# A change to a kernel

A Trainium2 kernel in raw Bass. Each change is traced through the code before it is run; then its result is given, and at the end why.

## The inputs

From the reference program:

~~~python
D_MODEL = 1024
BATCH = 1
SEQ = 256
DEPTH = 2
F32 = jnp.float32
RMS_EPS = 1e-6
NEG = -1e30
N_ATTN_HEADS = 8
ATTN_HEAD_DIM = 64
ATTN_WIDTH = N_ATTN_HEADS * ATTN_HEAD_DIM
REL_BUCKETS = 32
REL_MAX_DIST = 1024
SSD_HEADS = 24
SSD_HEAD_DIM = 64
SSD_INNER = SSD_HEADS * SSD_HEAD_DIM
SSD_GROUPS = 4
SSD_STATE = 128
SSD_CONV = 4
SSD_CHUNK = 128
SSD_XBC = SSD_INNER + 2 * SSD_GROUPS * SSD_STATE
SWA_KV_HEADS = 2
SWA_WINDOW = 128
SWA_BLOCK = 128
GDN_HEADS = 12
GDN_HEAD_DIM = 128
GDN_INNER = GDN_HEADS * GDN_HEAD_DIM
GDN_CONV = 4
GDN_CHUNK = 64
MOBA_BLOCK = 256
MOBA_TOPK = 3
MOBA_QBLOCK = 128
FFN_DIM = 2816
FFN_CONV = 3
MIX_WIDTH = SSD_INNER + ATTN_WIDTH
AB_SIZES = (SSD_INNER, SSD_XBC, SSD_HEADS, ATTN_WIDTH, SWA_KV_HEADS * ATTN_HEAD_DIM, SWA_KV_HEADS * ATTN_HEAD_DIM)
AB_COLS = sum(AB_SIZES)
AB_SPLITS = tuple(int(v) for v in np.cumsum(AB_SIZES)[:-1])
CD_COLS = sum(CD_SIZES)
CD_SPLITS = tuple(int(v) for v in np.cumsum(CD_SIZES)[:-1])
~~~

The reference program's inputs, by name, type and shape:

~~~text
x: float32 [1, 256, 1024]
c: float32 [1, 1024]
rel_bias: float32 [32, 8]
norm_w: float32 [2, 4, 1024]
ada_w: float32 [2, 1024, 6144]
ada_b: float32 [2, 6144]
ab_w_in: float32 [1, 1024, 4888]
ab_w_out: float32 [1, 2048, 1024]
ssd_conv_w: float32 [1, 4, 2560]
ssd_conv_b: float32 [1, 2560]
ssd_dt_bias: float32 [1, 24]
ssd_a_log: float32 [1, 24]
ssd_d: float32 [1, 24]
ssd_norm_w: float32 [1, 1536]
swa_sinks: float32 [1, 8]
cd_w_in: float32 [1, 1024, 7704]
cd_w_out: float32 [1, 2048, 1024]
gdn_conv_w: float32 [1, 4, 4608]
gdn_dt_bias: float32 [1, 12]
gdn_a_log: float32 [1, 12]
gdn_norm_w: float32 [1, 128]
ffn_w_up: float32 [2, 1024, 5632]
ffn_conv_w: float32 [2, 3, 5632]
ffn_conv_b: float32 [2, 5632]
ffn_w_down: float32 [2, 2816, 1024]
~~~

## The kernel

This version passes the check below. Parts that the changes do not touch are left out, as marked.

~~~python
from contextlib import ExitStack
import numpy as np
import concourse.bass as bass
from concourse import mybir
F32 = mybir.dt.float32
F32R = mybir.dt.float32r
ACT = mybir.ActivationFunctionType
ALU = mybir.AluOpType
AX = mybir.AxisListType
ds = bass.ds
P = 128
D_MODEL, SEQ = 1024, 256
DT = D_MODEL // P
NB = SEQ // P
# ... lines 15 to 39 left out
PRM, PRM_COLS = {}, 0
for _name, _rows in (("c", 8), ("ada_b", 96), ("norm", 64), ("conv0_w", 80), ("conv0_b", 20), ("ssd_norm", 12),
                     ("conv1_w", 144), ("gdn_norm", 1), ("up_w", 264), ("up_b", 88)):
    PRM[_name] = PRM_COLS
    PRM_COLS += _rows
PRM_G = -(-PRM_COLS // P)
# ... lines 46 to 49 left out
CST, CST_COLS = {}, 0
# ... lines 51 to 53 left out
    CST[_name] = CST_COLS
# ... lines 55 to 90 left out
def build(nc, w_dram, ada_dram, x_dram, prm_dram, row_dram, cst_dram, bucket_dram, rel_dram, scratch, out_dram):
    with ExitStack() as ctx:
        sem = lambda name: ctx.enter_context(nc.semaphore(name))
        cursor = [-(-nc.sbuf_base // 32) * 32]
        def sb(name, shape, dt=F32, at=None):
            size = int(np.prod(shape[1:])) * 4
            off = cursor[0] if at is None else at
            t = nc.alloc_sbuf_tensor_at(name, [P] + list(shape[1:]), dt, offset=off)
            if at is None:
                cursor[0] += -(-size // 32) * 32
            return t
# ... lines 102 to 105 left out
        KB = 1024
# ... lines 107 to 112 left out
        cst = sb("cst", [P, CST_COLS])
        prm = sb("prm", [P, PRM_G * P])
        rows = sb("rows", [P, ROW_COLS])
        mods = sb("mods", [P, 2, 6, DT])
        gain = sb("gain", [P, 2, 4, DT])
        c_cols = sb("c_cols", [P, DT])
        small = sb("small", [P, 34, 48])
        at_hi, at_lo = region(22 * KB), region(22 * KB)
# ... lines 121 to 124 left out
        ada_rows = sb("ada_rows", [P, 2, P], at=extra)
# ... lines 126 to 161 left out
        xs_tok = sb("xs_tok", [P, NB, 1536], at=arena + 20 * KB)
        b_tok = sb("b_tok", [P, SSD_G, P], at=arena + 32 * KB)
        cb = sb("cb", [P, NB, SSD_G, P], at=arena + 48 * KB)
# ... lines 165 to 167 left out
        mmat = sb("mmat", [P, 2, 4, P], at=arena + 68 * KB)
        cexp = sb("cexp", [P, 2, 4, P], at=arena + 72 * KB)
# ... lines 170 to 175 stand in the diff
        group_inv = sb("group_inv", [P, 256], at=arena + 77 * KB)
        y_mix = sb("y_mix", [P, ZT, SEQ], at=arena)
        NS = NB * GH
        v_tok = sb("v_tok", [P, NB, GH, GD], at=arena + 48 * KB)
        k_tok = sb("k_tok", [P, NB, GH, GD], at=arena + 36 * KB)
# ... lines 181 to 200 left out
        PB = [ctx.enter_context(nc.psum_tensor(f"proj{i}", [P, 512], F32)) for i in range(4)]
        AB = [ctx.enter_context(nc.psum_tensor(f"acc{i}", [P, 512], F32)) for i in range(4)]
        BANKS = PB + AB
        ada_ps = AB[3]
        def C(name, a=0, n=None, p0=0, p1=P):
            n = n or 128
            return cst[p0:p1, CST[name] + a:CST[name] + a + n]
# ... lines 208 to 219 left out
        ada_terms, ada_added, mods_read = sem("ada_terms"), sem("ada_added"), sem("mods_read")
# ... lines 221 to 223 left out
        gain_made, g_spread, g_copied = (sem(n) for n in ("gain_made", "g_spread", "g_copied"))
# ... lines 225 to 228 left out
        d_high, d_rows = sem("ssd_high"), sem("ssd_rows")
# ... lines 230 to 248 left out
        g_cum_mm, g_cum, g_tail, g_tot = (sem(n) for n in ("gdn_cum_mm", "gdn_cum", "gdn_tail", "gdn_total"))
        g_decay_mm, g_diff, g_decay, g_gram_mm, g_gram = (
# ... lines 251 to 277 left out
        before = {n: max((m for m in freed if m < n and bank_id(m) == bank_id(n)), default=None) for n in freed}
# ... lines 279 to 296 left out
        def ada_slots(m, count=1):
            if 8 <= m < 16:
                return (ada_first if m < 12 else ada_ssd)[:, m % 4:m % 4 + count], 16
            units_ = next(q for q in ADA_RINGS if m in q)
            size = ADA_RINGS[units_]
# ... lines 302 to 307 stand in the diff
        def S(name, a=0, n=48, p0=0, p1=P):
            names.setdefault(name, len(names))
            assert len(names) <= 34
            return small[p0:p1, names[name], a:a + n]
        NORM_AT = {"y_ms": 0, "y_part": 4, "y_rms": 6, "y_inv": 8, "x_ms": 10, "x_rms": 12, "x_inv": 14, "root_table": 16, "x_part": 17}
        M = lambda name, a, n: S("norm", NORM_AT[name] + a, n)
        def bc(ap, *shape):
            return ap.broadcast_to(list(shape))
# ... lines 316 to 350 left out
        def _(sp):
# ... lines 352 to 379 left out
            sp.dma_start(cst[:, 0:CST_FIRST], cst_dram[:, 0:CST_FIRST]).then_inc(in_landed[1], 16)
# ... lines 381 to 387 left out
            for half in range(2):
                for m in range(12, 16):
                    sp.dma_start(ada_slots(m)[0][:, :, 4 * half:4 * half + 4].rearrange("p o a b -> p o (a b)"),
                                 ada_dram[:, m:m + 1, 4 * half * P:4 * half * P + 4 * P]).then_inc(ada_late if half else ada_early, 16)
# ... lines 392 to 396 left out
            sp.dma_start(cst[:, CST_FIRST:CST_COLS], cst_dram[:, CST_FIRST:CST_COLS]).then_inc(in_landed[5], 16)
# ... lines 398 to 458 left out
            sp.wait_ge(ada_added, 92)
# ... lines 460 to 467 left out
        def _(pe):
            def mm(out, a, b, start=True, stop=True):
                return pe.matmul(out, a, b, start=start, stop=stop, skip_group_check=True)
            def ada_quad(i):
# ... lines 472 to 483 left out
                for k in range(8):
                    if i == 3 and k == 4:
                        landed()
                    for j in range(4):
                        last = mm(quad_rows(i)[32 * j:32 * j + 32, :], bc(c_cols[:, k:k + 1], P, 32), ada_slots(4 * i + j)[0][:, 0, k],
                                  k == 0, k == 7)
# ... lines 490 to 496 stand in the diff
                for q in range(len(ADA_GROUPS[p])):
                    last = mm(bank[:, m + q:m + q + 1], ada_buffer(p)[:, q], C("ones", 0, 1))
                last.then_inc(ada_added, len(ADA_GROUPS[p]))
# ... lines 500 to 503 left out
            def project_first(n, norm):
# ... lines 505 to 509 left out
                for t in range(8):
# ... lines 511 to 513 left out
                    pe.wait_ge(h_rounded, 8 * norm + t + 1)
# ... lines 515 to 520 left out
                    pe.wait_ge(h_ready, 8 * norm + t + 1)
# ... lines 522 to 527 left out
            def turn_dt(layer):
                bank = banks[PARTS[f"dt{layer}"][0]]
                pe.wait_ge(dt_copied, layer + 1)
                for b in range(NB):
                    last = mm(bank[:, SEQ + 24 * b:SEQ + 24 * b + 24], dt_rows[:, b * P:b * P + P], C("ident", 0, 24))
                last.then_inc(dt_turned, 1)
            def project(name, some=None, done=0):
                n0 = PARTS[name][0]
                def step(k, i, j):
                    if isinstance(k, int) and k < done:
# ... lines 538 to 544 stand in the diff
                    for a in range(2):
                        pe.wait_ge(w_split, 8 * i + 2 * n + a + 1)
                        hi, lo, _ = w_half(n, a)
# ... lines 548 to 577 left out
            def accumulate(post, some):
# ... lines 579 to 591 left out
                for k in some:
# ... lines 593 to 609 left out
                    for a in range(2):
                        pe.wait_ge(w_split, 2 * (n0 + k) + a + 1)
                        for b in range(NB):
                            last = products(k, a, b)
                        last.then_inc(w_used, 1)
                    ada_with(name, k)
                    if k == (10 if cnt == MIX_T else 16):
# ... lines 617 to 623 stand in the diff
            def turn_x(norm, b, banks_):
                pe.wait_ge(x_diag, 2 * norm + b + 1)
                for m in banks_:
                    for k in (2 * m, 2 * m + 1):
                        last = mm(acc(k)[:, b * P:b * P + P], x[:, b, k * P:k * P + P], diag[:, b])
                    if b:
                        last.then_inc(x_turned, 1)
# ... lines 631 to 645 left out
            def attention(layer):
# ... lines 647 to 651 left out
                for h in range(AH):
# ... lines 653 to 657 left out
                    mm(AB[h % 3][:, SEQ:SEQ + P], q_[:, P:2 * P], k_[:, 0:P]).then_inc(s_scored, 1)
# ... lines 659 to 726 left out
            def ssd():
# ... lines 728 to 761 left out
                def decay_rows(n):
# ... lines 763 to 765 left out
                    if n in (0, 6):
                        pe.wait_ge(d_rows, b + 1)
                    pick = bc(four[0:64, h0 // 4 + 2 * b:h0 // 4 + 2 * b + 1], 64, P)
                    mm(AB[n % 2][:, :], pick, cum_rows[0:64, b].rearrange("p a b -> p (a b)")).then_inc(d_decay_mm, 1)
# ... lines 770 to 827 left out
            def turn_values(n):
# ... lines 829 to 833 left out
                for q in range(4):
                    b, h = (4 * n + q) // GH, (4 * n + q) % GH
                    last = pe.transpose(AB[(n + 2) % 4][:, q * P:q * P + P], conv1[:, 24 + h, b * P:b * P + P], C("ident"))
                last.then_inc(v_turned, 1)
            def decay_sums():
# ... lines 839 to 854 stand in the diff
                        b, h = (8 * m + q) // GH, (8 * m + q) % GH
                        for j in range(2):
                            t = slice(b * P + j * GC, b * P + j * GC + GC)
# ... lines 858 to 882 left out
            def gdn():
# ... lines 884 to 964 left out
                for n, (g, b) in enumerate(OUT_STEPS):
# ... lines 966 to 970 left out
                    for q in range(4):
                        last = mm(PB[1 + n % 3][:, q * P:q * P + P], o_tok[:, b, 4 * g + q], C("ident", GC, P))
# ... lines 973 to 976 left out
            for g in range(PRM_G):
                last = pe.transpose(PB[g // 4][:, (g % 4) * P:(g % 4 + 1) * P], prm_rows[:, g, :], C("ident"))
            last.then_inc(prm_turned, 1)
# ... lines 980 to 987 stand in the diff
                        last = mm((PB[0], AB[0])[v][0:AH, 0:384], rel[0:33, :], bucket[0:33, v, :])
# ... lines 989 to 996 stand in the diff
            pe.wait_ge(in_landed[5], 16)
            project("q0")
# ... lines 999 to 1056 left out
        def _(act):
            chain = [0]
            def link(ins):
                chain[0] += 1
                ins.then_inc(act_step, 1)
                act.wait_ge(act_step, chain[0])
            def ada_copy(i):
                act.wait_ge(ada_rows_mm, i + 1)
                if i >= 2:
                    act.wait_ge(ada_added, 4 * i - 4)
                act.activation(ada_rows[:, i % 2], quad_rows(i), ACT.Copy).then_inc(ada_copied, 1)
            def round_half(n, a, i=0):
                if n >= UNITS:
                    return
                if a == 0:
                    act.wait_ge(w_landed[n % 4], 16 * i + 16 * (n // 4 + 1))
                if n - 2 in FIRST:
                    act.wait_ge(w_used, 2 * n - 4)
                elif 2 * n + a >= 4 and n not in FIRST:
                    act.wait_ge(w_used, 8 * i + 2 * n + a - 3)
                hi, _, src = w_half(n, a)
                act.activation(hi, src, ACT.Copy).then_inc(w_rounded, 1)
# ... lines 1079 to 1123 left out
            def up(layer):
                base = 2 * FT * layer
                def first(k, i, j, ps):
                    half, s = j % 2, j // 2 % 2
# ... lines 1128 to 1130 left out
                    act.activation((yv if half else yg)[:, s], ps, ACT.Identity, bias=b, scale=w).then_inc(up_first, 1)
                def finish(k, i, j):
# ... lines 1133 to 1137 left out
                    else:
                        act.wait_ge(prod_done, FT * layer + pair + 1)
                        act.nop(nofuse=True)
                        act.activation(a_hi[:, ds(pair, 1), :], prod[:, s:s + 1], ACT.Copy).then_inc(g_rounded, 1)
# ... lines 1142 to 1144 left out
            def gain_rows(post):
                act.wait_ge(g_spread, post + 1)
                for a in range(2):
                    act.activation(G_ROWS[post][:, a], G_BANKS[post][a][:, :], ACT.Copy).then_inc(g_copied, 1)
# ... lines 1149 to 1168 left out
            def mean_squares(norm):
                for b in range(NB):
                    if norm == 0:
                        act.wait_ge(in_landed[2], 16)
                    else:
                        act.wait_ge(x_ready, 3 * norm - 2 + b)
                    w = D_MODEL if norm == 0 or b == 0 else 512
                    act.activation(x_junk[:, b, 0:w], x[:, b, 0:w], ACT.Square, scale=D_MODEL ** -0.5, accum_out=M("x_ms", b, 1)).then_inc(x_sq, 1)
                    act.wait_ge(x_sq, 2 * norm + b + 1)
                    if w == 512:
                        act.wait_ge(x_part, norm)
                    act.activation(M("x_rms", b, 1), M("x_ms", b, 1), ACT.Sqrt, bias=M("x_part", 0, 1) if w == 512 else EPS).then_inc(x_root, 1)
            def pre_norm(norm, first_unit):
                layer, which = norm // 2, norm % 2
                if norm:
# ... lines 1184 to 1195 stand in the diff
                        act.activation(h_hi[:, k], acc(k), ACT.Identity, bias=shift, scale=g).then_inc(h_rounded, 1)
                        act.activation(yr[:, k], acc(k), ACT.Identity, bias=shift, scale=g).then_inc(h_plain, 1)
                    else:
                        act.wait_ge(h_scaled, 4 * norm + k // 4 * 2 + k % 2 + 1)
                        act.activation(h_hi[:, k], yr[:, k], ACT.Copy).then_inc(h_rounded, 1)
                if norm == 0:
                    round_half(1, 0)
                    round_half(1, 1)
            def attention(layer):
                n8 = AH * layer
                act.wait_ge(s_max, layer + 1)
                for h in range(AH):
                    if layer and h == 4:
                        stream("v1", some=(3,))
                        act.wait_ge(w_used, 2 * (PARTS["v1"][0] + 4))
                        for b in range(NB):
                            act.activation(att_v[:, b], V_BANK[b][:, :], ACT.Copy).then_inc(copied, 2)
# ... lines 1213 to 1229 left out
                for h in range(AH):
# ... lines 1231 to 1233 left out
                    act.activation(probs_t[:, h % 4], AB[h % 3][:, 0:384], ACT.Copy).then_inc(s_copied, 1)
# ... lines 1235 to 1245 left out
            def attention_out(layer, t):
                act.wait_ge(s_out, AH * layer + 2 * t + 2)
                act.activation(a_hi[:, 18 + t], O_BANK[t % 2][:, 0:SEQ], ACT.Copy).then_inc(s_rounded, 1)
# ... lines 1249 to 1257 left out
            def copy_z(k, i, j, ps):
                act.activation(zs[:, k], ps, ACT.Copy).then_inc(copied, 1)
# ... lines 1260 to 1265 left out
            def ssd():
                flat = lambda ap: ap.rearrange("p a b -> p (a b)")
                def item(m, dst, width=512):
                    act.wait_ge(d_item_mm, m + 1)
                    act.activation(dst, AB[m % 4][:, 0:width], ACT.Copy).then_inc(d_item, 1)
# ... lines 1271 to 1279 left out
                act.activation(cum_t[0:64].rearrange("p a b -> p (a b)"), PB[2][0:64, P:3 * P], ACT.Copy).then_inc(d_high, 1)
# ... lines 1281 to 1315 left out
                for g in range(SSD_G):
                    stream("out0", some=(2 + g,))
                    act.wait_ge(d_mix, g + 1)
                    act.activation(a_hi[:, 3 * g:3 * g + 3], y_mix[:, 3 * g:3 * g + 3], ACT.Copy).then_inc(d_rounded, 1)
# ... lines 1320 to 1323 left out
            def key_squares(n):
# ... lines 1325 to 1327 left out
                for q in range(4):
                    act.activation(k_junk[:, q], AB[n % 4][:, q * P:q * P + P], ACT.Square,
                                   accum_out=S("k_sum", 4 * n + q, 1)).then_inc(k_sqd, 1)
            def key_root():
# ... lines 1332 to 1337 stand in the diff
                    act.activation(S(f"tot{j}", 0, 24), S(f"tot{j}", 0, 24), ACT.Exp).then_inc(g_tot, 1)
            def decays(n):
                flat = lambda ap: ap.rearrange("p a b -> p (a b)")
                act.wait_ge(g_diff, n + 1)
                act.activation(flat(egc[:, 4 * n:4 * n + 4]), AB[n % 4][:, :], ACT.Exp)
                d_ = flat(dec[:, 4 * n:4 * n + 4])
                act.activation(d_, d_, ACT.Exp).then_inc(g_decay, 1)
            def gdn():
# ... lines 1346 to 1350 left out
                for q in range(4):
                    r = slice(32 * q, 32 * q + 32)
                    act.activation(block_rows[r, :, q], block_inv[r], ACT.Copy).then_inc(b_moved, 1)
                stream("z1", z_to_silu, some=(7,))
                for u, bank in enumerate(BLOCK_BANKS):
# ... lines 1356 to 1358 left out
                    act.activation(dst, src, ACT.Copy).then_inc(b_moved, 1)
                stream("z1", z_to_silu, some=(8,))
                for lv in range(LEVELS):
                    for m in range(3):
                        s8 = slice(8 * m, 8 * m + 8)
                        act.wait_ge(i_y_mm, 3 * lv + m + 1)
                        act.activation(flat(step_y[:, s8]), BANKS[m][:, :], ACT.Copy).then_inc(i_y, 1)
# ... lines 1366 to 1368 left out
                for n, (c, g) in enumerate(SCAN):
# ... lines 1370 to 1376 left out
                    act.activation(o_tok[r, b, 4 * g:4 * g + 4], bank[r, :].rearrange("p (a d) -> p a d", a=4),
                                   ACT.Copy).then_inc(c_o, 1)
# ... lines 1379 to 1381 left out
                for n, (g, b) in enumerate(OUT_STEPS):
# ... lines 1383 to 1385 left out
                    act.activation(a_hi[:, 4 * g:4 * g + 4, b * P:b * P + P], o_t[:, n % 3], ACT.Copy).then_inc(o_rounded, 1)
# ... lines 1387 to 1391 left out
            def values(k, i, j, ps):
                act.activation(v_rows[:, :], ps, ACT.Copy).then_inc(v0_copied, 1)
            def turned_values():
                act.wait_ge(v0_turned, 1)
                act.activation(att_v[:, :, 0:P], banks[PARTS["v0"][0]][:, SEQ:2 * SEQ].rearrange("p (b c) -> p b c", b=NB),
                               ACT.Copy).then_inc(copied, 1)
            def mixer(layer):
                stream(f"dt{layer}", lambda k, i, j, ps: act.activation(dt_rows[:, :], ps, ACT.Copy).then_inc(dt_copied, 1))
                conv(layer)
                query = lambda k, i, j, ps: act.activation(att_q[:, j], backwards(ps), ACT.Copy, scale=AD ** -0.5).then_inc(copied, 1)
# ... lines 1402 to 1439 left out
                stream(f"out{layer}", some=range(2 if layer else 6, MIX_T))
            act.wait_ge(prm_ready, 1)
# ... lines 1442 to 1449 stand in the diff
            pre_norm(1, PARTS["up0"][0])
            ada_copy(11)
            ada_copy(12)
# ... lines 1453 to 1463 left out
        def _(dve):
            chain = [0]
            def link(ins):
                chain[0] += 1
                ins.then_inc(dve_step, 1)
                dve.wait_ge(dve_step, chain[0])
            def fl(ap):
                return ap.rearrange("p a b -> p (a b)")
            def split_half(n, a, i=0):
                if n >= UNITS:
                    return
                hi, lo, src = w_half(n, a)
                dve.wait_ge(w_rounded, 8 * i + 2 * n + a + 1)
                dve.tensor_tensor(lo, src, hi.bitcast(F32), ALU.subtract).then_inc(w_split, 1)
            def ada_term(m, k, i=0):
# ... lines 1479 to 1481 left out
                if k == 0:
                    for q in range(count):
                        dve.wait_ge(ada_landed[(m + q) % 8], 16 * (m // 8) + 8 * i)
                    if p >= 2:
                        dve.wait_ge(ada_added, ADA_GROUPS[p - 2][-1] + 1 + 4 * i)
                    dve.tensor_scalar(dst, w, c_, None, ALU.mult).then_inc(ada_terms, 1)
                else:
                    dve.wait_ge(ada_terms, 8 * p + k + 8 * i)
                    dve.scalar_tensor_tensor(dst, w, c_, dst, ALU.mult, ALU.add).then_inc(ada_terms, 1)
            def stream(name, work=None, after=None, some=None):
                n0, cnt = PARTS[name]
                def step(k, i, j):
# ... lines 1494 to 1515 left out
                    if n in FIRST:
                        for half in halves:
                            half()
                        halves = []
                    if work is not None:
                        work(k, i, j, banks[n][:, 0:SEQ], halves)
                    for half in halves:
# ... lines 1523 to 1532 stand in the diff
                    units(dve, name, step)
                else:
# ... lines 1535 to 1538 left out
            def taps(dst, w, ps, width, done, base, between):
                for s in range(1, width):
# ... lines 1541 to 1544 left out
                    dve.scalar_tensor_tensor(dst(slice(s, SEQ)), ps(slice(0, SEQ - s)), w(width - 1 - s), dst(slice(s, SEQ)),
                                             ALU.mult, ALU.add).then_inc(done, 1)
            def read_dt(layer):
# ... lines 1548 to 1551 left out
                two = lambda t: S(t, 0, 2 * heads).rearrange("p (a b) -> p a b", a=2)
# ... lines 1553 to 1556 left out
                dve.tensor_tensor(two("dtx"), v[:, :, layer * heads:(layer + 1) * heads], b_, ALU.add).then_inc(dt_read, 1)
# ... lines 1558 to 1566 left out
            def up(layer):
                base = 2 * FT * layer
                def work(k, i, j, ps, halves):
                    half, s = j % 2, j // 2 % 2
# ... lines 1571 to 1580 left out
                def after(k, i, j):
                    if j % 2:
                        pair = 2 * i + j // 2
                        dve.wait_ge(g_rounded, FT * layer + pair + 1)
                        dve.tensor_tensor(a_lo[:, ds(pair, 1), :], prod[:, j // 2 % 2:j // 2 % 2 + 1],
                                          a_hi[:, ds(pair, 1), :].bitcast(F32), ALU.subtract).then_inc(g_ready, 1)
                stream(f"up{layer}", work, after)
            def read_mods(a, b, bank):
# ... lines 1589 to 1594 stand in the diff
                w, g = prm[:, c:c + 8], gain[:, layer, which]
                section = {0: 1, 1: 2, 2: 4, 3: 5}[which]
                m = mods[:, layer, section]
                if which % 2 == 0:
                    link(dve.scalar_tensor_tensor(g, m, 1.0, w, ALU.add, ALU.mult))
                else:
                    link(dve.tensor_tensor(g, m, w, ALU.mult))
                dve.sem_inc(gain_made, 1)
# ... lines 1603 to 1613 stand in the diff
                def add(b):
                    dve.wait_ge(y_root, 2 * post + b + 1)
                    link(dve.reciprocal(M("y_inv", b, 1), M("y_rms", b, 1)))
                    dve.wait_ge(y_scaled, 4 * post + 2 * b + 2)
                    for c in (slice(0, D_MODEL),) if b == 0 else (slice(0, 512), slice(512, D_MODEL)):
                        dve.scalar_tensor_tensor(x[:, b, c], yn[:, b].rearrange("p a c -> p (a c)")[:, c], M("y_inv", b, 1), x[:, b, c],
                                                 ALU.mult, ALU.add).then_inc(x_ready, 1)
                dve.wait_ge(g_copied, 2 * post + 2)
                for b in range(NB):
                    dve.wait_ge(y_sqd, 4 * post + 2 * b + 1)
                    scaled(0, b)
                    dve.tensor_scalar(M("y_part", b, 1), M("y_ms", b, 1), EPS_COL, None, ALU.add).then_inc(y_part, 1)
# ... lines 1626 to 1630 left out
                if post < 3:
                    unit_x(post + 1, 0)
                    dve.wait_ge(x_ready, 3 * post + 3)
                    dve.tensor_tensor_reduce(x_junk[:, 1, 512:D_MODEL], x[:, 1, 512:D_MODEL], x[:, 1, 512:D_MODEL], 1.0 / D_MODEL, EPS_COL,
                                             ALU.mult, ALU.add, M("x_part", 0, 1)).then_inc(x_part, 1)
            def unit_x(norm, b):
                dve.wait_ge(x_root, 2 * norm + b + 1)
                link(dve.reciprocal(M("x_inv", b, 1), M("x_rms", b, 1)))
                dve.tensor_scalar(diag[:, b], C("ident"), M("x_inv", b, 1), None, ALU.mult).then_inc(x_diag, 1)
            def pre_norm(norm, first_unit):
                layer, which = norm // 2, norm % 2
# ... lines 1642 to 1645 left out
                def plain(k):
                    dve.wait_ge(x_turned, 4 * norm + k // 2 + 1)
                    dve.tensor_scalar(yr[:, k], acc(k), gain[:, layer, 2 * which, k:k + 1], mods[:, layer, 3 * which, k:k + 1],
                                      ALU.mult, ALU.add).then_inc(h_scaled, 1)
                def rest(k):
                    if k // 2 % 2 == 0:
                        dve.wait_ge(h_plain, 4 * norm + k // 4 * 2 + k % 2 + 1)
                    else:
                        dve.wait_ge(h_scaled, 4 * norm + k // 4 * 2 + k % 2 + 1)
# ... lines 1655 to 1662 stand in the diff
                n8 = AH * layer
                heads = lambda ap, half: ap.rearrange("p (a b) -> p a b", a=2)[:, :, 4 * half:4 * half + 4]
                dve.wait_ge(hankel_landed, 16 * (layer + 1))
                for h in range(AH):
                    dve.wait_ge(s_scored, n8 + h + 1)
                    dve.tensor_tensor_reduce(scores[:, h, 0:SEQ], AB[h % 3][:, 0:SEQ], biases[layer][:, h], 1.0, -3e38, ALU.add, ALU.max,
# ... lines 1669 to 1676 left out
                two = lambda t: S(t, 0, 16).rearrange("p (a b) -> p a b", a=2)
# ... lines 1678 to 1703 left out
                for t in range(4):
# ... lines 1705 to 1707 left out
                    dve.tensor_tensor(a_lo[:, 18 + t], O_BANK[t % 2][:, 0:SEQ], a_hi[:, 18 + t].bitcast(F32), ALU.subtract).then_inc(s_ready, 1)
                    if layer == 0 and t < 2:
                        stream("z0", some=(2 + t,))
            def gates(layer):
# ... lines 1712 to 1719 left out
                dve.tensor_scalar(S("be1", 0, 24), S("be", 0, 24), 1.0, None, ALU.add).then_inc(gate_ln, 1)
# ... lines 1721 to 1728 left out
                two = lambda t: S(t, 0, n).rearrange("p (a b) -> p a b", a=2)
                a_ = bc(S("a", 0, heads).rearrange("p (a b) -> p a b", a=1), P, 2, heads)
                dve.scalar_tensor_tensor(two("da"), two("dt"), -1.0, a_, ALU.mult, ALU.mult).then_inc(gate_ready, 1)
            def ssd():
# ... lines 1733 to 1745 left out
                dve.tensor_tensor(S("tail", 0, 24), PB[2][:, 48:72], S("cum", 0, 24), ALU.subtract).then_inc(d_cum, 1)
                dve.wait_ge(d_tail, 1)
                dve.tensor_tensor(xd[:, :].rearrange("p (h d) -> p h d", h=24), xs_tok[:, 0].rearrange("p (h d) -> p h d", h=24),
                                  bc(S("tail", 0, 24).rearrange("p (h d) -> p h d", d=1), P, 24, 64), ALU.mult).then_inc(d_xd, 1)
                dve.wait_ge(d_high, 1)
                low = cum_t[32:64].rearrange("p a b -> p (a b)")
                link(dve.tensor_tensor(low, PB[2][32:64, P:3 * P], low.bitcast(F32), ALU.subtract))
                dve.tensor_copy(four[0:64], C("four", 0, 8, 0, 64))
                for b in range(NB):
                    dve.tensor_tensor(cum_rows[0:64, b], bc(cum_t[0:64, b:b + 1].bitcast(F32), 64, 4, P),
                                      bc(C("mod_four", 0, 4, 0, 64).rearrange("p (a t) -> p a t", t=1), 64, 4, P), ALU.mult).then_inc(d_rows, 1)
# ... lines 1757 to 1819 left out
            def mix_rest(g):
                dve.wait_ge(d_rounded, g + 1)
                for k in range(3 * g, 3 * g + 3):
                    dve.tensor_tensor(a_lo[:, k], y_mix[:, k], a_hi[:, k].bitcast(F32), ALU.subtract).then_inc(mix_ready, 1)
            stack = lambda ap, n: bc(ap.rearrange("p (s d) -> p s d", d=1), ap.shape[0], ap.shape[1], n)
            three = lambda bank: bank[:, :].rearrange("p (a d) -> p a d", a=8)
            def decay_sums():
                dve.wait_ge(g_cum_mm, 1)
                link(dve.tensor_copy(S("cum", 0, 24), PB[2][:, 0:24]))
# ... lines 1829 to 1834 stand in the diff
                b, h = 4 * n // GH, 4 * n % GH
                dve.tensor_tensor(k_tok[:, b, h:h + 4], AB[n % 4][:, :].rearrange("p (a d) -> p a d", a=4),
                                  stack(S("tail", 4 * n, 4), GD), ALU.mult).then_inc(k_copied, 1)
            def scaled_beta():
                dve.wait_ge(k_sqd, 24)
                link(dve.tensor_scalar(S("k_inv", 0, 24), S("k_sum", 0, 24), EPS_COL, None, ALU.add))
                link(dve.reciprocal(S("k_inv", 0, 24), S("k_inv", 0, 24)))
# ... lines 1842 to 1848 left out
            def decays(n):
                keep = bc(C("keep_chunk", 0, GC).rearrange("p (a d) -> p a d", a=1), P, 4, GC)
                dve.wait_ge(g_decay_mm, n + 1)
# ... lines 1852 to 1857 left out
            def query_lengths():
                dve.wait_ge(q_summed, 6)
                dve.tensor_scalar(S("o_eps", 0, 24), PB[3][:, 96:120], EPS_COL, EPS_COL * GD, ALU.add, ALU.mult).then_inc(q_read, 1)
# ... lines 1861 to 1889 left out
            def gdn():
# ... lines 1891 to 1894 left out
                for lv in range(LEVELS):
                    for m in range(3):
# ... lines 1897 to 1903 left out
                        dve.tensor_tensor(inv_t[:, s8], inv_t[:, s8], three(BANKS[m]), ALU.subtract).then_inc(i_inv, 1)
                        if (lv, m) in Z_WITH:
                            stream("z1", some=(Z_WITH[lv, m],))
                def residual(n):
# ... lines 1908 to 1913 left out
                    else:
                        dve.wait_ge(c_ks_mm, n - 2)
                        dve.tensor_tensor(resid[r, c % 2, n % 2], v_tok[r, b, 4 * g:4 * g + 4],
                                          BANKS[0][r, :].rearrange("p (a d) -> p a d", a=4), ALU.subtract).then_inc(c_resid, 1)
# ... lines 1918 to 1946 left out
                def o_rest(n):
# ... lines 1948 to 1950 left out
                    dve.tensor_tensor(a_lo[:, 4 * g:4 * g + 4, t], o_t[:, n % 3], a_hi[:, 4 * g:4 * g + 4, t].bitcast(F32),
                                      ALU.subtract).then_inc(o_split, 1)
# ... lines 1953 to 1960 left out
                dve.scalar_tensor_tensor(S("o_rms", 0, 24), S("o_rms", 0, 24), 1.0 / GD, S("o_eps", 0, 24), ALU.mult, ALU.add).then_inc(o_ms, 1)
# ... lines 1962 to 1982 left out
            def mixer(layer):
# ... lines 1984 to 1988 left out
                if layer:
                    for k in range(4):
# ... lines 1991 to 1993 left out
                        elif k == 1:
                            decay_sums()
# ... lines 1996 to 2001 stand in the diff
                            keys(4)
                            keys(5)
# ... lines 2004 to 2012 left out
                    read_mods(72, 80, PB[3])
# ... lines 2014 to 2016 left out
                if layer == 0:
                    stream("v0")
                    attention(0)
# ... lines 2020 to 2026 stand in the diff
                stream(f"out{layer}", some=range(2 if layer else 6, MIX_T))
            dve.memset(rel[32:33, :], 1.0)
            dve.wait_ge(prm_turned, 1)
            dve.tensor_copy(prm[:, 0:512], PB[0][:, :])
            dve.tensor_copy(prm[:, 512:PRM_G * P], PB[1][:, 0:PRM_G * P - 512]).then_inc(prm_ready, 1)
            dve.wait_ge(c_ready, 1)
            dve.wait_ge(vec_mm, 1)
            for v in range(2):
                last = dve.tensor_copy(bias_vec[0:AH, v], (PB[0], AB[0])[v][0:AH, 0:384])
# ... lines 2036 to 2045 stand in the diff
            mixer(0)
            post_norm(0)
            pre_norm(1, PARTS["up0"][0])
# ... lines 2049 to 2092 left out
def unit_columns(w, first, count, width=P):
    v = w[:, first:first + count * width].reshape(8, P, count, width)
    return v.transpose(1, 2, 0, 3).reshape(P, count, 8 * P)
# ... lines 2096 to 2099 left out
def kernel(**inputs):
# ... lines 2101 to 2106 left out
    def mixer_units(w, n_z, n_conv, n_att, gates_at, z_at, conv_at, att_at, wide):
        gates = np.concatenate([w[:, gates_at:gates_at + 24], zeros], axis=1)
        return ([unit_columns(gates, 0, 1), unit_columns(w, conv_at, n_conv), unit_columns(w, att_at, n_att)]
                + ([unit_wide(w, wide)] if wide else []) + [unit_columns(w, z_at, n_z)])
    def ffn_units(layer):
        w = v["ffn_w_up"][layer]
        both = np.stack([unit_columns(w, 0, FT), unit_columns(w, FT * P, FT)], axis=2)
        return [both.reshape(P, 2 * FT, 8 * P), unit_rows(v["ffn_w_down"][layer])]
    ab, cd = v["ab_w_in"][0], v["cd_w_in"][0]
# ... lines 2116 to 2122 stand in the diff
    rows = np.concatenate([v[k].reshape(1, -1) for k in ("ssd_dt_bias", "ssd_a_log", "ssd_d", "swa_sinks", "gdn_dt_bias",
                                                         "gdn_a_log")], axis=1)
    arrays = {
        "w_stream": w_stream, "ada_stream": ada_stream,
        "x_tiles": np.ascontiguousarray(v["x"][0].reshape(NB, P, D_MODEL).transpose(1, 0, 2)),
        "prm": np.ascontiguousarray(prm), "rows": np.ascontiguousarray(rows),
        "constants": constants(), "buckets": bucket_rows(), "rel_bias": np.ascontiguousarray(v["rel_bias"]),
# ... lines 2130 to 2138 left out
~~~

## The check

Each version is built for the chip and then run in the instruction-level simulator with its race detector on. The run must end, and the outputs must be finite and agree with the reference within bounds. A version can fail by a data race, a semaphore race, a deadlock, NaN or inf, wrong values, a read of memory that it has not written, or a refusal by the build. The simulator fills memory that was never written with NaN and refuses most reads of bytes that still belong to an earlier tile.

## Change 1, to the kernel above

~~~diff
--- before.py
+++ after.py
@@ -170,6 +170,9 @@
         cum_t = sb("cum_t", [P, NB, P], F32R, at=extra + 1 * KB)
         cum_rows = sb("cum_rows", [P, NB, 4, P], F32R, at=extra + 2 * KB)
         four = sb("four", [P, 8], F32R, at=extra + 6 * KB)
+        chunk_t = sb("chunk_t", [P, P], F32R, at=at_hi + 2 * KB)
+        chunk_rows = sb("chunk_rows", [P, 4, P], F32R, at=at_hi + 2 * KB + 512)
+        chunk_four = sb("chunk_four", [P, 8], F32R, at=at_hi + 4 * KB + 512)
         y_ssd = sb("y_ssd", [P, ZT, SEQ], at=at_lo)
         y_sq = sb("y_sq", [P, 4, 3, SEQ], at=arena + 64 * KB)
         group_rms = sb("group_rms", [P, 256], at=arena + 76 * KB)
@@ -302,6 +305,7 @@
             ring = ada_long if size == 8 else ada_out1 if size == 6 else ada_ssd if units_[0] == 36 else ada_mid if m in ADA_MID else ada_first
             return ring[:, m % size:m % size + count], size
         quad_rows = lambda i: (PB[2 - i % 2] if i < 4 else PB[2] if i > 10 else PB[3] if i > 6 else PB[2] if i == 5 else AB[3])[:, P * (i % 2 + 1):P * (i % 2 + 2)]
+        ada_column = lambda i: (0, 8, 4, 12)[i] if i < 4 else 4 * i
         ada_buffer = lambda p: (ada_pairs if 72 <= ADA_GROUPS[p][0] < 92 else ada_sum)[:, p % 2]
         ada_group = lambda m: next(p for p, q in enumerate(ADA_GROUPS) if m in q)
         names = {}
@@ -490,7 +494,7 @@
                 last.then_inc(ada_rows_mm, 1)
             def ada_turn(i):
                 pe.wait_ge(ada_copied, 13 if i > 10 else i + 1)
-                mm((PB[2] if i > 10 else PB[3])[:, 4 * i:4 * i + 4], ada_rows[:, i % 2], cst[:, CST["ident"]:CST["ident"] + P:32]).then_inc(ada_added, 4)
+                mm((PB[2] if i > 10 else PB[3])[:, ada_column(i):ada_column(i) + 4], ada_rows[:, i % 2], cst[:, CST["ident"]:CST["ident"] + P:32]).then_inc(ada_added, 4)
             def ada_sums(m, bank):
                 p = ada_group(m)
                 pe.wait_ge(ada_terms, 8 * p + 8)
@@ -538,7 +542,7 @@
                         return
                     n = n0 + j
                     if name == "up0" and isinstance(k, int) and k == 3:
-                        pe.wait_ge(mods_read, 3)
+                        pe.wait_ge(mods_read, 4)
                     if before[n] is not None:
                         s, at, per = freed[before[n]]
                         pe.wait_ge(s, 4 * per * i + at)
@@ -617,7 +621,7 @@
                         spread_gain(post)
             def spread_gain(post):
                 layer, which = post // 2, 2 * (post % 2) + 1
-                pe.wait_ge(gain_made, 4 * layer + which + 1)
+                pe.wait_ge(gain_made, 4 * layer + which + 2)
                 for k in range(DT):
                     last = mm(G_BANKS[post][k // 4][:, (k % 4) * P:(k % 4) * P + P], bc(gain[:, layer, which, k:k + 1], P, P), C("ident"))
                 last.then_inc(g_spread, 1)
@@ -839,16 +843,18 @@
                 pe.wait_ge(gate_ready, 2)
                 either = [bc(C("same_chunk", j * GC, 1), P, P) for j in range(2)]
                 for q, summed in enumerate([C("triu_chunk"), C("same_chunk")] + either):
-                    last = mm(PB[2][:, 24 * q:24 * q + 24], summed, S("da", 0, 24))
+                    mm(PB[2][:, 24 * q:24 * q + 24], summed, S("da", 0, 24))
+                for r in (0, 32):
+                    last = mm(PB[2][r:r + 32, P:2 * P], S("da", 0, 32), C("triu_chunk"))
                 last.then_inc(g_cum_mm, 1)
             def decays(n):
                 if n < 4:
                     pe.wait_ge(v_copied, n + 3)
                 else:
                     pe.wait_ge(g_decay, n - 3)
-                for q in range(4):
-                    last = mm(AB[n % 4][:, q * P:q * P + P], bc(S("da", 4 * n + q, 1), P, P), C("triu_chunk"))
-                last.then_inc(g_decay_mm, 1)
+                pe.wait_ge(d_rows, NB + 1)
+                mm(AB[n % 4][:, :], bc(chunk_four[0:64, n:n + 1], 64, P),
+                   chunk_rows[0:64].rearrange("p a b -> p (a b)")).then_inc(g_decay_mm, 1)
             def gram(m):
                 for w, rhs in ((0, 12), (1, 0)):
                     for q in range(8):
@@ -980,8 +986,10 @@
             pe.wait_ge(c_ready, 1)
             for i in range(4):
                 ada_quad(i)
-                if i:
+                if i in (1, 3):
                     ada_turn(i - 1)
+                if i == 3:
+                    continue
                 if i == 0:
                     pe.wait_ge(in_landed[4], 32)
                     for v in range(2):
@@ -989,8 +997,11 @@
                     last.then_inc(vec_mm, 1)
                 if i == 1:
                     pe.wait_ge(vec_copied, 1)
-                if i in (1, 2):
-                    turn_x(0, i - 1, range(4))
+                    turn_x(0, 0, range(4))
+                    ada_turn(1)
+                    turn_x(0, 1, range(4))
+                if i == 2:
+                    pe.wait_ge(mods_read, 1)
             ada_turn(3)
             project_first(PARTS["dt0"][0], 0)
             project("conv0")
@@ -1184,12 +1195,17 @@
                     mean_squares(norm)
                     round_half(first_unit + 1, 0)
                     round_half(first_unit + 1, 1)
+                    act.wait_ge(gain_made, 4 * layer + 2 * which + 2)
                 else:
-                    round_half(0, 0)
-                    round_half(0, 1)
-                act.wait_ge(gain_made, 4 * layer + 2 * which + 1)
+                    act.wait_ge(gain_made, 1)
                 for k in range(DT):
                     m = k // 2
+                    if norm == 0 and k == 4:
+                        ada_copy(2)
+                        ada_copy(3)
+                        round_half(0, 0)
+                        round_half(0, 1)
+                        act.wait_ge(gain_made, 2)
                     act.wait_ge(x_turned, 4 * norm + m + 1)
                     g, shift = gain[:, layer, 2 * which, k:k + 1], mods[:, layer, 3 * which, k:k + 1]
                     if m % 2 == 0:
@@ -1332,6 +1348,8 @@
                 act.wait_ge(k_sqd, 24)
                 act.activation(S("k_len", 0, 24), S("k_sum", 0, 24), ACT.Sqrt, bias=EPS).then_inc(k_root, 1)
             def tails():
+                act.wait_ge(g_cum_mm, 1)
+                act.activation(chunk_t[0:64], PB[2][0:64, P:2 * P], ACT.Copy).then_inc(d_high, 1)
                 act.wait_ge(g_cum, 1)
                 act.activation(S("tail", 0, 24), S("tail", 0, 24), ACT.Exp).then_inc(g_tail, 1)
                 for j in range(2):
@@ -1442,8 +1460,7 @@
             act.activation(c_cols[:, :], prm[:, PRM["c"]:PRM["c"] + 8], ACT.Silu).then_inc(c_ready, 1)
             ada_copy(0)
             mean_squares(0)
-            for i in range(1, 4):
-                ada_copy(i)
+            ada_copy(1)
             pre_norm(0, PARTS["dt0"][0])
             mixer(0)
             post_norm(0)
@@ -1523,10 +1540,10 @@
                         half()
                     if name == "up0" and isinstance(k, int) and k == 1:
                         read_mods(44, 52, PB[2])
-                        make_gain(0, 3, 3)
+                        make_gain(0, 3, 4)
                     if name == "down1" and isinstance(k, int) and k == 3:
                         read_mods(92, 96, PB[2])
-                        make_gain(1, 3, 7)
+                        make_gain(1, 3, 8)
                     if after is not None and j:
                         after(k - 1, i, j - 1)
                 if some is None:
@@ -1589,6 +1606,14 @@
                 dve.wait_ge(ada_added, b)
                 m = mods[:, :, :, :].rearrange("p l s k -> p (l s k)")
                 dve.tensor_tensor(m[:, a:b], bank[:, a:b], prm[:, PRM["ada_b"] + a:PRM["ada_b"] + b], ALU.add).then_inc(mods_read, 1)
+            def first_mods(half):
+                k = slice(4 * half, 4 * half + 4)
+                two = lambda ap: ap.rearrange("p (s k) -> p s k", s=2)[:, :, k]
+                dve.wait_ge(ada_added, 8 * half + 8)
+                dve.tensor_tensor(mods[:, 0, 0:2, k], two(PB[3][:, 0:16]), two(prm[:, PRM["ada_b"]:PRM["ada_b"] + 16]), ALU.add).then_inc(mods_read, 1)
+                dve.wait_ge(mods_read, half + 1)
+                dve.scalar_tensor_tensor(gain[:, 0, 0, k], mods[:, 0, 1, k], 1.0, prm[:, PRM["norm"] + 4 * half:PRM["norm"] + 4 * half + 4],
+                                         ALU.add, ALU.mult).then_inc(gain_made, 1)
             def make_gain(layer, which, mods_at):
                 dve.wait_ge(mods_read, mods_at)
                 c = PRM["norm"] + (4 * layer + which) * 8
@@ -1603,11 +1628,11 @@
             def late_gains(name):
                 if name == "down0":
                     read_mods(52, 72, PB[0])
-                    make_gain(1, 0, 4)
-                    make_gain(1, 1, 4)
+                    make_gain(1, 0, 5)
+                    make_gain(1, 1, 5)
                 elif name == "out1":
                     read_mods(80, 92, PB[1])
-                    make_gain(1, 2, 6)
+                    make_gain(1, 2, 7)
             def post_norm(post):
                 def scaled(a, b):
                     dve.tensor_tensor(yn[:, b, a], y_bank(a, b)[:, :], G_ROWS[post][:, a], ALU.mult).then_inc(y_scaled, 1)
@@ -1655,8 +1680,15 @@
                     dve.wait_ge(h_rounded, DT * norm + k + 1)
                     dve.tensor_tensor(h_lo[:, k], yr[:, k], h_hi[:, k].bitcast(F32), ALU.subtract).then_inc(h_ready, 1)
                 for g in (0, 4):
+                    if norm == 0 and g:
+                        first_mods(1)
+                        split_half(0, 0)
+                    if norm == 0:
+                        dve.wait_ge(gain_made, g // 4 + 1)
                     plain(g + 2)
                     plain(g + 3)
+                    if norm == 0 and g:
+                        split_half(0, 1)
                     for k in range(g, g + 4):
                         rest(k)
             def attention(layer):
@@ -1829,6 +1861,13 @@
                 for j in range(2):
                     dve.tensor_copy(S(f"tot{j}", 0, 24), PB[2][:, 48 + 24 * j:72 + 24 * j])
                 dve.tensor_tensor(S("tail", 0, 24), PB[2][:, 24:48], S("cum", 0, 24), ALU.subtract).then_inc(g_cum, 1)
+            def chunk_sums():
+                dve.wait_ge(d_high, 2)
+                low = chunk_t[32:64]
+                link(dve.tensor_tensor(low, PB[2][32:64, P:2 * P], low.bitcast(F32), ALU.subtract))
+                link(dve.tensor_copy(chunk_four[0:64], C("four", 0, 8, 0, 64)))
+                dve.tensor_tensor(chunk_rows[0:64], bc(chunk_t[0:64].bitcast(F32).rearrange("p (a b) -> p a b", a=1), 64, 4, P),
+                                  bc(C("mod_four", 0, 4, 0, 64).rearrange("p (a t) -> p a t", t=1), 64, 4, P), ALU.mult).then_inc(d_rows, 1)
             def keys(n):
                 dve.wait_ge(g_tail, 1)
                 dve.wait_ge(k_sqd, 4 * n + 4)
@@ -1996,6 +2035,7 @@
                         elif k == 3:
                             for n in range(4):
                                 keys(n)
+                            chunk_sums()
                     for k in range(4):
                         stream("k1", some=(k,))
                         if k == 0:
@@ -2020,7 +2060,7 @@
                     ssd()
                     read_mods(16, 44, PB[3])
                     for which_ in range(1, 3):
-                        make_gain(0, which_, 2)
+                        make_gain(0, which_, 3)
                 else:
                     attention(1)
                     gdn()
@@ -2036,10 +2076,7 @@
             last.then_inc(vec_copied, 1)
             unit_x(0, 0)
             unit_x(0, 1)
-            read_mods(0, 16, PB[3])
-            make_gain(0, 0, 1)
-            split_half(0, 0)
-            split_half(0, 1)
+            first_mods(0)
             pre_norm(0, PARTS["dt0"][0])
             split_half(1, 0)
             split_half(1, 1)
@@ -2116,7 +2153,9 @@
     w_stream = np.ascontiguousarray(np.concatenate(
         mixer_units(ab, ZT, XBC_T, 6, 4096, 0, 1536, 4120, None) + [out_units(v["ab_w_out"][0])] + ffn_units(0)
         + mixer_units(cd, ZT, GQ_T, 8, 6144, 4608, 0, 6168, 7192) + [out_units(v["cd_w_out"][0])] + ffn_units(1), axis=1))
-    ada_stream = np.ascontiguousarray(np.concatenate([unit_columns(v["ada_w"][layer], 0, 48) for layer in range(2)], axis=1))
+    ada_order = [*range(4), *range(8, 12), *range(4, 8), *range(12, 2 * 48)]
+    ada_stream = np.concatenate([unit_columns(v["ada_w"][layer], 0, 48) for layer in range(2)], axis=1)
+    ada_stream = np.ascontiguousarray(ada_stream[:, ada_order])
     prm = np.concatenate([v[k].reshape(-1, P) for k in ("c", "ada_b", "norm_w", "ssd_conv_w", "ssd_conv_b", "ssd_norm_w",
                                                         "gdn_conv_w", "gdn_norm_w", "ffn_conv_w", "ffn_conv_b")])
     prm = np.concatenate([prm, np.zeros((PRM_G * P - PRM_COLS, P), np.float32)]).reshape(PRM_G, P, P).transpose(1, 0, 2)
~~~

### Trace

1. The diff, hunk by hunk.
 - Layout: `chunk_t` (512 B), `chunk_rows` (2 KB) and `chunk_four` (32 B) at `at_hi`+2 KB to 4.5 KB+32.
 - `ada_column`: quad 1 turns into columns 8:12, quad 2 into 4:8. `ada_turn` uses it.
 - PE waits: `mods_read` 3→4; `gain_made` in `spread_gain` up by one.
 - PE `decay_sums`: two more matmuls into `PB[2][r:r+32, P:2P]`. `decays`: one F32R matmul instead of four.
 - PE start loop: the turns and `turn_x` move; `mods_read` ≥ 1 is added at i=2.
 - ACT `pre_norm`: the norm 0 waits are split, and `ada_copy(2)`, `ada_copy(3)` and `round_half(0, ·)` move to k=4.
 - ACT `tails`: wait `g_cum_mm`, then copy `PB[2][0:64, P:2P]` to `chunk_t`.
 - ACT preamble: only `ada_copy(0)` and `ada_copy(1)`.
 - DVE: the `make_gain` counts move, `first_mods` and `chunk_sums` are new, and `pre_norm` takes the late half.
 - Host: `ada_order`.

2. Does the reordered weight stream match the columns? `ada_order` is 0..3, 8..11, 4..7, 12 onward. Quad 1 uses stream slots 4..7, originals 8..11, and turns them into columns 8:12. Quad 2 uses slots 8..11, originals 4..7, into 4:8. Quad 3 is unchanged. After turns 0 and 1, `PB[3]` holds 0:4 and 8:12, exactly what `first_mods(0)` reads through `two(...)` with k=0:4. `first_mods(1)` takes k=4:8 at `ada_added` 16. The values agree.

3. Can the start deadlock? PE: quad 0, vec; quad 1, turn 0, wait `vec_copied`, `turn_x(0,0)`, turn 1, `turn_x(0,1)`; quad 2, wait `mods_read` 1; quad 3, turn 2; then turn 3. DVE does `unit_x` for both blocks and then `first_mods(0)` at `ada_added` 8, which turns 0 and 1 give after `ada_copy(0)` and `ada_copy(1)`. ACT passes `gain_made` 1 and does k=0,1; for k=2,3 it waits `h_scaled`, which DVE supplies from `plain(2)` and `plain(3)`. At k=4 ACT does `ada_copy(2)` (needs `ada_added` 4) and `ada_copy(3)` (needs 8). PE's turns 2 and 3 then take `ada_added` to 16, DVE's `first_mods(1)` raises `gain_made` to 2, and ACT continues. `round_half(0,0)` precedes DVE's `split_half(0,0)`. No cycle in the printed lines.

4. Does PE write `PB[3]` while DVE reads it? The first read is `first_mods(0)`; PE's next write there, turn 2, stands behind `pe.wait_ge(mods_read, 1)`. The second read follows turn 3, and `project_first` waits `h_rounded` and `h_ready`, whose later values need `gain_made` 2. These orders hold, bank included.

5. Counts. `mods_read`: 1, 2 from `first_mods`; 16:44 gives 3, 44:52 gives 4, 52:72 gives 5, 72:80 gives 6, 80:92 gives 7, 92:96 gives 8. The calls name 3, 4, 5, 7 and 8. `gain_made`: 2 after the first gain, then one each; norm 1 asks 0+2+2=4, after gains 1 and 2 of layer 0, and `spread_gain(0)` asks 1+2=3. All consistent.

6. Is the new decay algebra right? The matmul with `S("da", 0, 32)` as stationary gives row h, column t: the chunk cumulative of column h, twice, at rows 0:32 and 32:64. ACT rounds both; DVE replaces the lower half by its remainder. `four` picks rows of group n and `mod_four` places row 4n+q in slot q, so bank columns q*P+t hold column 4n+q, as before. Columns 24:32 of `da` are past the 24 used in this layer, but SSD wrote 2×24=48 of them, so they are finite, and groups 6 and 7 are never picked by n=0..5. The output starts at partitions 0 and 32, which is legal. The `d_high` total is 1+1=2, `d_rows` 2+1=3; the waits name 2 and `NB + 1`=3.

7. Are `chunk_four` and `chunk_rows` complete at PE's read? `link` waits out each of the first two DVE instructions, the multiply increments `d_rows`, and PE waits 3. The bytes lie in a 22 KB region, the size of 22 rows of `a_hi`; if it is that buffer, rows 2 to 4 are involved, and ACT writes them at `o_rounded`, after the decays are consumed. Other tenants of `at_hi` are in lines left out.

8. Now `PB[2]` in layer 1. PE's last matmul increments `g_cum_mm`. DVE `decay_sums` does `dve.wait_ge(g_cum_mm, 1)` and reads `PB[2][:, 0:24]`, then both `tot` ranges, then 24:48, whose instruction increments `g_cum`. ACT `tails` formerly began with `act.wait_ge(g_cum, 1)` and only touched SBUF. It now does `act.wait_ge(g_cum_mm, 1)` and reads `PB[2][0:64, P:2 * P]` before that wait. So one increment releases both engines onto the same bank, quadrants 0 and 1. Is there an order? `g_cum` is waited for only after the ACT read; DVE waits `d_high` 2 only in `chunk_sums`, long after its four reads. Neither direction is ordered here.

9. Do disjoint columns and two reads make that harmless? The Trainium skill's PSUM page says a ScalarE read with a VectorE read of one bank × quadrant raises `PSUM_COLLISION`, disjoint columns included, and colliding reads return wrong data. The surrounding code treats it so: `keys` waits `k_sqd` 4n+4 before reading `AB[n % 4]`, which ACT's squares only read; `scaled(0, b)` follows `y_sqd`; `pre_norm` gives ACT and DVE alternating pairs of `acc`. The new ACT read has no such wait.

10. Could an earlier ACT wait imply `g_cum`? The call site of `tails` is not printed. The retained `act.wait_ge(g_cum, 1)` right after the copy suggests that nothing before it supplied that order. The later read in `chunk_sums` waits `d_high` 2, so that pair is ordered; only the `decay_sums` reads are exposed.

11. Weighing: startup, counts, algebra and rounding hold. The one uncovered access is ACT's `chunk_t` copy against DVE's four reads of `PB[2]`, both released by `g_cum_mm`. The likely failure is a PSUM bank conflict reported as a data race; the remaining doubt is the unprinted call site of `tails` and how strictly two reads are judged.

Verdict before the run: it fails with a data race (chance of passing: 33 in 100).

### Result

The version failed with a data race.

~~~text
PsumBankConflict: PSUM bank conflict (core 0): Activation READ(proj2) and the earlier DVE READ(proj2) both use PSUM bank 2, partitions 0-31, and nothing orders them: the earlier instruction is DVE instruction #958 and engine Activation is only synchronized with DVE instructions through #952.
Prior Instruction I-10288 : DVE TensorTensor out=[dt.float32@small_61_set+576:[[1632, 128], [1, 24]]] in=[dt.float32@proj2_set+24:[[512, 128], [1, 24]], dt.float32@small_61_set+624:[[1632, 128], [1, 24]]] op=AluOpType.subtract  update:S[gdn_cum]++1
Current Instruction I-7768 : ACT Activation wait:S[gdn_cum_mm]>=1 out=[dt.float32r@chunk_t_112_set:[[128, 64], [1, 128]]] in=[dt.float32@proj2_set+128:[[512, 64], [1, 128]], 0, 1, 0] func=ActivationFunctionType.Copy  update:S[ssd_high]++1
~~~

## Trying a fix

Step 8 found it: I-7768 is the `chunk_t` copy behind `gdn_cum_mm` ≥ 1, and I-10288 the last `decay_sums` read of `proj2`, DVE #958, while ACT is synchronized through #952. The copy needs `g_cum` first; `tails` already waits for it one line later.

~~~diff
--- before.py
+++ after.py
@@ -1349,7 +1349,6 @@
                 act.activation(S("k_len", 0, 24), S("k_sum", 0, 24), ACT.Sqrt, bias=EPS).then_inc(k_root, 1)
             def tails():
-                act.wait_ge(g_cum_mm, 1)
+                act.wait_ge(g_cum, 1)
                 act.activation(chunk_t[0:64], PB[2][0:64, P:2 * P], ACT.Copy).then_inc(d_high, 1)
-                act.wait_ge(g_cum, 1)
                 act.activation(S("tail", 0, 24), S("tail", 0, 24), ACT.Exp).then_inc(g_tail, 1)
                 for j in range(2):
~~~

The increment of `g_cum` sits on DVE's last read in `decay_sums`, which itself follows `g_cum_mm`, so the copy comes after the matmuls and all those reads. ACT waited for `g_cum` here anyway, and the `d_high` increment that now comes behind it is waited for by DVE only in `chunk_sums`, after DVE has raised `g_cum`, so no cycle is added, and no count changes. The remaining risk is a hidden fault: `chunk_sums` reads `PB[2]` later than any earlier reader did, and PE's next writer of that bank, or another tenant of `at_hi`, may lie in left-out lines. Chance of passing: 68 in 100.

The patched version passed the check.

The run confirms that waiting for `g_cum` before the copy cures the fault: the copy now follows every `PB[2]` read in `decay_sums`, and the values agree. It gives up only the overlap of the copy with those reads, and no other part of the change. The later users of `PB[2]` and `at_hi`, on which the forecast guessed at left-out lines, raised no error; the patched version was not run on a chip.

## Why change 1 failed

The deciding rule is in the message and in the Trainium skill's PSUM page: two engines may not use one bank and 32-partition quadrant at once, reads against reads included. Before the change, `tails` waited for `g_cum` first and its printed lines touched SBUF alone.

On a chip, overlapping reads would raise `PSUM_COLLISION` and mostly return wrong data, by that page; not run.

The trace in hindsight. Steps 8 and 9 decided it and hold: the first found the missing order, the second the rule that disjoint columns and two reads still collide.

The result settles both doubts of steps 10 and 11: no earlier ACT wait covered `g_cum`, and the checker does reject two reads. Step 10 rested on the unprinted call site of `tails`. Step 7's link from the 22 KB region to `a_hi` was a marked guess. The patched version leaves that placement and the startup reordering as they were.

To carry over. When a change gives an engine a new PSUM access, find every access by another engine to that bank and quadrant, reads included, and check that waits order each of them before the new access or after it. A wait that two readers share for the matmul that filled the bank does not order the readers against each other.
